# A change to a kernel

A Trainium2 kernel in raw Bass. Each change is traced through the code before it is run; then its result is given, and at the end why.

## The inputs

From the reference program:

~~~python
D_MODEL = 2048
BATCH = 1
SEQ = 256
DEPTH = 1
HEAD_DIM = 128
MIX_WIDTH = D_MODEL
N_HEADS = MIX_WIDTH // HEAD_DIM
N_HEADS_MOBA = N_HEADS // 2
N_HEADS_DIL = N_HEADS - N_HEADS_MOBA
W_MOBA = N_HEADS_MOBA * HEAD_DIM
W_DIL = N_HEADS_DIL * HEAD_DIM
QKV_SPLITS = (W_MOBA, 2 * W_MOBA, 3 * W_MOBA, 3 * W_MOBA + W_DIL, 3 * W_MOBA + 2 * W_DIL)
ROT_DIM = HEAD_DIM // 4
ROPE_THETA = 500000.0
MOBA_BLOCK = 256
MOBA_TOPK = 3
MOBA_QCHUNK = 32
DIL_PAIRS = ((128, 1), (512, 4), (2048, 16))
DIL_BLOCK = 128
D_FF = 4 * D_MODEL
CONV_WIDTH = 3
RMS_EPS = 1e-6
SCALE = HEAD_DIM ** -0.5
NEG = -1e30
kernel_name = 'hymba_moba_dilated_convffn_block'
_drawn_inputs = setup_inputs
def setup_inputs(seed: int = 0) -> dict:
    key = jax.random.key(seed)
    ks = jax.random.split(key, 14)
    f32 = jnp.float32
    def nrm(k, shape, scale):
        return jax.random.normal(k, shape, f32) * scale
    def gain(k, n):
        return 1.0 + 0.02 * jax.random.normal(k, (DEPTH, n), f32)
    return {
        'x': jax.random.normal(ks[0], (BATCH, SEQ, D_MODEL), f32),
        'positions': jnp.broadcast_to(jnp.arange(SEQ, dtype=jnp.int32), (BATCH, SEQ)),
        'attn_pre_g': gain(ks[1], D_MODEL),
        'w_qkv': nrm(ks[2], (DEPTH, D_MODEL, 3 * MIX_WIDTH), D_MODEL ** -0.5),
        'moba_out_g': gain(ks[3], W_MOBA),
        'dil_out_g': gain(ks[4], W_DIL),
        'w_o': nrm(ks[5], (DEPTH, MIX_WIDTH, D_MODEL), MIX_WIDTH ** -0.5),
        'attn_post_g': gain(ks[6], D_MODEL),
        'ffn_pre_g': gain(ks[7], D_MODEL),
        'w_gate': nrm(ks[8], (DEPTH, D_MODEL, D_FF), D_MODEL ** -0.5),
        'w_up': nrm(ks[9], (DEPTH, D_MODEL, D_FF), D_MODEL ** -0.5),
        'conv_w': nrm(ks[10], (DEPTH, CONV_WIDTH, D_FF), CONV_WIDTH ** -0.5),
        'conv_b': nrm(ks[11], (DEPTH, D_FF), 0.01),
        'w_down': nrm(ks[12], (DEPTH, D_FF, D_MODEL), D_FF ** -0.5),
        'ffn_post_g': gain(ks[13], D_MODEL),
    }
def setup_inputs(seed=0):
    import zlib
    import numpy as np
    out = dict(_drawn_inputs(seed))
    spreads = {}
    factors = {'moba_out_g': 17.632,
     'dil_out_g': 16.813,
     'attn_post_g': 3.406,
     'ffn_pre_g': 3.417,
     'conv_b': 24.02,
     'ffn_post_g': 16.659}
    for name, (base, spread) in spreads.items():
        noise = np.random.default_rng([zlib.crc32(name.encode()), seed]).standard_normal(out[name].shape)
        drawn = base * np.exp(spread * noise) if base else spread * noise
        out[name] = __import__('jax').numpy.asarray(drawn.astype(out[name].dtype))
    for name, factor in factors.items():
        out[name] = (out[name] * factor).astype(out[name].dtype)
    return out
~~~

## The kernel

This version passes the check below. Parts that the changes do not touch are left out, as marked.

~~~python
from contextlib import ExitStack
import concourse.bass as bass
from concourse import mybir
ALU = mybir.AluOpType
ACT = mybir.ActivationFunctionType
AX_X = mybir.AxisListType.X
F32 = mybir.dt.float32
F32R = mybir.dt.float32r
I32 = mybir.dt.int32
P = 128
SEQ = 256
D = 2048
DFF = 4 * D
DH = 128
HEADS = D // DH
# ... lines 16 to 18 left out
KT = D // P
FT = DFF // P
CHUNK = 512
CT = CHUNK // P
QUADS = HEADS // CT
CHUNKS_PER_GROUP = GROUP_W // CHUNK
UNIT = 1024
RING = 4
CHUNK_UNITS = KT // 2
QUAD_UNITS = 3 * CHUNK_UNITS
OUT_CHUNKS = D // CHUNK
O_START = QUADS * QUAD_UNITS
O_UNITS = OUT_CHUNKS * CHUNK_UNITS
F_START = O_START + O_UNITS
F_ITERS = DFF // CHUNK
# ... lines 34 to 48 left out
class Chain:
    def __init__(self, eng, sem):
        self.eng, self.sem, self.base, self.n = eng, sem, 0, 0
    def link(self, ins):
        ins.then_inc(self.sem, 1)
# ... lines 54 to 58 left out
    def enter(self, i, first, per_step):
        self.entry = self.base + self.n
        self.base = (i - first) * per_step + self.entry
        self.per_step, self.n = per_step, 0
# ... lines 63 to 69 stand in the diff
        def sb(name, shape, dt=F32):
            return ctx.enter_context(nc.sbuf_tensor(name, shape, dt))
        def sem(name):
            return ctx.enter_context(nc.semaphore(name))
# ... lines 74 to 79 left out
        hT_hi, hT_lo = hT[:, :, 0, :], hT[:, :, 1, :]
# ... lines 81 to 83 left out
        ident = sb("ident", [P, P])
        ones = sb("ones", [P, P])
        diag = sb("diag", [P, TT, P])
        post_g = sb("post_g", [P, D])
        ffn_g = sb("ffn_g", [P, D])
        cols = sb("cols", [P, 3 * KT])
# ... lines 90 to 107 left out
        KIB = 1024
# ... lines 109 to 113 left out
        def place(name, shape, dt=F32, at=None):
            if at is not None:
                plan["at"] = at
            size = 4
            for n in shape[1:]:
                size *= n
            t = nc.alloc_sbuf_tensor_at(name, shape, dt, offset=arena_at + plan["at"])
            plan["at"] += size
            assert plan["at"] <= ARENA, (name, plan["at"])
            return t
# ... lines 124 to 132 left out
        pT = place("pT", [P, KEYS])
        o_sq = place("o_sq", [P, SEQ])
        sq_sum = [place(f"sq_sum{g}", [P, SEQ]) for g in range(2)]
        shuffled = [place(f"shuffled{s}", [ROT, SEQ]) for s in range(2)]
        mask_t = place("mask_t", [P, 2, KEYS])
        count_t = place("count_t", [P, 2, KEYS])
        row_max = sb("row_max", [P, TT])
# ... lines 140 to 145 stand in the diff
        conv_acc = [place(f"conv_acc{s}", [P, SEQ]) for s in range(2)]
        act_g = place("act_g", [P, CT, SEQ])
        a_hi = [place(f"a_hi{s}", [P, 2, SEQ], F32R) for s in range(2)]
        a_lo = [place(f"a_lo{s}", [P, 2, SEQ], F32R) for s in range(2)]
        trash = place("trash", [P, TT, D], at=0)
        y_out = place("y_out", [P, TT, D], at=0)
        square_out = place("square_out", [P, TT * OUT_CHUNKS, CHUNK])
        angle = place("angle", [ROT, SEQ], at=48 * KIB)
# ... lines 154 to 173 stand in the diff
        s_used = sem("unit_used")
        s_xT = sem("resid_transposed")
        s_hT_hi = sem("hT_hi_ready")
        s_hT_lo = sem("hT_lo_ready")
# ... lines 178 to 195 left out
        s_max = sem("row_max_ready")
# ... lines 197 to 227 left out
        HALF = CHUNK_UNITS // 2
        o_units = ([(c, kp) for c in range(OUT_CHUNKS) for kp in range(HALF)]
# ... lines 230 to 237 stand in the diff
            return i * QUAD_UNITS + CHUNK_UNITS
        def k_done(i):
            return i * QUAD_UNITS + 2 * CHUNK_UNITS
        def v_done(i):
            return i * QUAD_UNITS + 3 * CHUNK_UNITS
        def y_done(c):
            return O_START + o_last[c] + 1
        def gate_done(i):
            return i * F_UNITS + (F_START + CHUNK_UNITS)
# ... lines 247 to 252 stand in the diff
        o_rows = w_o.rearrange("(k p) n -> p k n", p=P)
        gate_rows = w_gate.rearrange("(k p) n -> p k n", p=P)
# ... lines 255 to 258 left out
        def _(sp):
            def load(rnd, s, src, parts):
                wait_from(sp, s_lo, 4 * rnd + s - 3)
                dst = stage[s][:, :].rearrange("p (a n) -> p a n", a=parts)
                sp.dma_start(dst, src).then_inc(s_stage[s], 16)
# ... lines 264 to 277 stand in the diff
                sp.dma_start(cols[:, KT:2 * KT], ffn_pre_g).then_inc(s_const, 16)
                sp.dma_start(cols[:, 2 * KT:3 * KT], moba_dil_g).then_inc(s_const, 16)
# ... lines 280 to 301 stand in the diff
                         down_rows[:, bass.ds(i * 4 + 2 * (n // 4) + n % 2, 1),
                                   (n % 4 // 2) * UNIT:(n % 4 // 2 + 1) * UNIT], 1)
            for t in range(TT):
                for c in (0, 2):
                    sp.wait_ge(s_res, t * OUT_CHUNKS + c + 1)
                    sp.dma_start(out_rows[:, t, c * CHUNK:(c + 1) * CHUNK],
                                 y_out[:, t, c * CHUNK:(c + 1) * CHUNK]).then_inc(s_store, 16)
# ... lines 309 to 316 stand in the diff
            nc.scalar.activation(table_warm[:, :], ones[:, 0:1], ACT.Copy)
            def high_part(rnd, s):
                act.wait_ge(s_stage[s], 16 * (rnd + 1))
                wait_from(act, s_used, 4 * rnd + s - 3)
                nc.scalar.copy(w_hi[s][:, :], stage[s][:, :]).then_inc(s_hi, 1)
            def first_high_part():
# ... lines 323 to 333 stand in the diff
                nc.scalar.activation(trash[:, t, cs], resid[:, t, cs], ACT.Square,
                                     accum_out=x_sumsq[:, t, c:c + 1]).then_inc(s_sumsq, 1)
            def attend(i, n, at):
                for h in range(CT):
                    g = i * CT + (h - CT)
                    if n == at[h] + 4:
                        act.wait_ge(s_max, g + 1)
# ... lines 341 to 343 left out
                    if n == at[h] + 7:
                        act.wait_ge(s_pT, g + 1)
                        nc.scalar.copy(pT[:, :], bank[O_BANK][:, 0:KEYS]).then_inc(s_pT_out, 1)
                    if n == at[h] + 8:
                        act.wait_ge(s_pv, g + 1)
                        nc.scalar.copy(oT[:, bass.ds(g, 1), :],
                                       bank[O_BANK][:, 0:SEQ]).then_inc(s_o_out, 1)
# ... lines 351 to 353 left out
            def v_rows(i):
                act.wait_ge(s_used, v_done(i))
                for t in range(TT):
                    nc.scalar.activation(V[:, t, :], bank[V_BANK + t][:, :], ACT.Copy,
                                         scale=rms_row[:, t:t + 1]).then_inc(s_v_out, 1)
            def mix_high(half):
# ... lines 360 to 371 stand in the diff
                            high_part(0, 1)
                            high_part(0, 2)
                        if 1 <= n < KT // 2:
# ... lines 375 to 384 stand in the diff
                        continue
                    high_part(i * (QUAD_UNITS // RING) + n // RING, n % RING)
# ... lines 387 to 389 left out
                    if isinstance(i, int) and n in (10, 14):
# ... lines 391 to 424 left out
            def gate_cross_out(i, n):
# ... lines 426 to 431 left out
                nc.scalar.copy(gate_cross[j % 2][:, :],
                               bank[GATE_BANKS[j]][:, SEQ:2 * SEQ]).then_inc(s_gate_cross, 1)
            def up_cross_out(i, n):
# ... lines 435 to 440 left out
                nc.scalar.copy(up_cross[j % 2][:, :],
                               bank[UP_BANKS[j]][:, SEQ:2 * SEQ]).then_inc(s_up_cross, 1)
            def ffn_gelu(i, n):
# ... lines 444 to 447 left out
                act.wait_ge(s_conv, i * CT + j + 1)
                nc.scalar.activation(act_g[:, j, :], conv_acc[j % 2][:, :],
# ... lines 450 to 456 stand in the diff
                    high_parts_ahead(n + 2, n + 3)
                if n > KT // 2 + 1:
                    high_parts_ahead(n, n + 1)
                if 1 <= n <= 6:
                    t, k = ((0, 2), (0, 3), (1, 0), (1, 1), (1, 2), (1, 3))[n - 1]
                    act.wait_ge(s_resid, (k + 1, OUT_CHUNKS + k + 2)[t])
                    residual_sumsq(t, k)
# ... lines 464 to 474 left out
            def down(i):
                for n in range(D_UNITS):
                    if n % 4 == 0:
                        kk = n // 4
# ... lines 479 to 482 left out
                        nc.scalar.copy(a_hi[kk][:, :, :],
                                       aT[:, bass.ds(i * 4 + 2 * kk, 2), :]).then_inc(s_a_hi, 1)
# ... lines 485 to 506 left out
        def _(pool):
            chain = Chain(pool, s_pool)
            nc.gpsimd.memset(ones[:, :], 1.0).then_inc(s_ones, 1)
# ... lines 510 to 557 left out
            def scale_gelu(i, j):
                pool.wait_ge(s_gelu, i * CT + j + 1)
                nc.gpsimd.tensor_tensor(act_g[:, j, :], act_g[:, j, :], rms_bc[:, :],
                                        ALU.mult).then_inc(s_gelu_rms, 1)
# ... lines 562 to 568 left out
        def _(dve):
            chain = Chain(dve, s_dve)
            def low_part(rnd, s):
                dve.wait_ge(s_hi, 4 * rnd + s + 1)
                wait_from(dve, s_used, 4 * rnd + s - 3)
                nc.vector.tensor_tensor(w_lo[s][:, :], stage[s][:, :], w_hi[s][:, :].bitcast(F32),
                                        ALU.subtract).then_inc(s_lo, 1)
            def first_low_part():
                dve.wait_ge(s_hi_first, 1)
                nc.vector.tensor_tensor(w_lo[0][:, 0:CHUNK], stage[0][:, 0:CHUNK],
                                        w_hi[0][:, 0:CHUNK].bitcast(F32), ALU.subtract).then_inc(s_lo_first, 1)
# ... lines 580 to 591 stand in the diff
                chain.link(nc.vector.tensor_reduce(sumsq[:, t0:t1], parts[:, t0:t1, :], AX_X, ALU.add))
                chain.settle()
            def mean_square_of(t):
                nc.vector.tensor_scalar(var[:, t:t + 1], sumsq[:, t:t + 1], 1.0 / D, EPS,
                                        ALU.mult, ALU.add).then_inc(s_var, 1)
            def mean_square(width):
                nc.vector.tensor_scalar(var[:, :], sumsq[:, :], 1.0 / width, EPS,
                                        ALU.mult, ALU.add).then_inc(s_var, 1)
            def diagonals(k, factor=rms_row):
                dve.wait_ge(s_rms, k + 1)
                for t in range(TT):
                    nc.vector.tensor_scalar(diag[:, t, :], ident[:, :], factor[:, t:t + 1], None,
                                            ALU.mult).then_inc(s_diag, 1)
# ... lines 605 to 611 stand in the diff
                chain.settle()
                chain.link(nc.vector.tensor_scalar(angle[:, :], turns[:, :], rope_c[:, 0:1], None, ALU.mult))
                chain.settle()
                chain.link(nc.vector.tensor_scalar(turns[:, :], angle[:, :], 0.15915494309189535, ROUND_MAGIC,
                                                   ALU.mult, ALU.add))
                chain.settle()
                chain.link(nc.vector.tensor_scalar(turns[:, :], turns[:, :], ROUND_MAGIC, None, ALU.subtract))
# ... lines 619 to 624 left out
            def sine_inputs():
# ... lines 626 to 630 left out
                nc.vector.tensor_scalar(cos_arg[:, :], cos_arg[:, :], -1.0, 1.5707963267948966,
                                        ALU.mult, ALU.add).then_inc(s_angle, 1)
            def sign_sines():
                dve.wait_ge(s_sin, 2)
                nc.vector.tensor_scalar(rope_sin[:, :], rope_sin[:, :], rope_c[:, 1:2], None,
                                        ALU.mult).then_inc(s_table, 1)
            def attend(i, n, at, group):
                for h in range(CT):
                    g = i * CT + (h - CT)
                    if n == at[h] + 4:
# ... lines 641 to 648 left out
                        nc.vector.tensor_scalar(neg_max[:, :], row_max[:, :], -SCALE, None,
                                                ALU.mult).then_inc(s_max, 1)
                    if n == at[h] + 5:
# ... lines 652 to 662 left out
                        for t, (a, b) in enumerate(((0, P), (P, KEYS))):
                            nc.vector.tensor_scalar(probs[:, a:b], probs[:, a:b], rden[:, t:t + 1], None,
                                                    ALU.mult).then_inc(s_prob, 1)
            def take_head(i, part, h):
                t, b, done, left = ((qT, Q_BANK, q_done, s_q_out), (kT, K_BANK, k_done, s_k_out))[part]
                dve.wait_ge(s_used, done(i))
                wait_from(dve, s_score, i * CT + (h - CT + 1)
                          if not (isinstance(i, int) and i == 0) else 0)
                nc.vector.tensor_tensor(t[:, h, :], bank[b + h // 2][:, (h % 2) * SEQ:(h % 2 + 1) * SEQ],
                                        rms_bc[:, :], ALU.mult).then_inc(left, 1)
                dve.wait_ge(left, i * CT + h + 1)
                idx = i * (2 * CT) + part * CT + h
                wait_from(dve, s_rope, idx - 1 if not (isinstance(i, int) and i == 0 and part == 0 and h < 2)
                          else 0)
# ... lines 677 to 683 stand in the diff
                                        ALU.mult, ALU.add).then_inc(s_var, 1)
            def mix_heads(half):
                for k in range(half * CT, (half + 1) * CT):
                    nc.vector.scalar_tensor_tensor(out=oT[:, k, :], in0=oT[:, k, :],
                                                   scalar=cols[:, 2 * KT + k:2 * KT + k + 1],
                                                   in1=group_bc[:, :], op0=ALU.mult,
                                                   op1=ALU.mult).then_inc(s_mix, 1)
            def mix_low(half):
                dve.wait_ge(s_mix_hi, half + 1)
                sl = slice(half * CT, (half + 1) * CT)
                nc.vector.tensor_tensor(mixT_lo[:, sl, :], oT[:, sl, :], mixT_hi[:, sl, :].bitcast(F32),
                                        ALU.subtract).then_inc(s_mix_lo, 1)
            def quad(i):
                first = isinstance(i, int) and i == 0
# ... lines 698 to 704 stand in the diff
                    if first and n == 0:
                        first_low_part()
                    if first and n == 1:
                        low_part(0, 1)
                        low_part(0, 2)
                    if first and 1 <= n < KT // 2:
                        low_part((n + 2) // RING, (n + 2) % RING)
                    if not first or n > KT // 2 + 1:
                        low_part(i * (QUAD_UNITS // RING) + n // RING, n % RING)
                    if first and n == 4:
                        angles()
                    if first and n == 6:
# ... lines 717 to 731 stand in the diff
                        group_stats(0)
                        diagonals(1, group_row)
                    if last and n in (7, 10):
                        mix_heads((n - 7) // 3)
                    if last and n in (10, 14):
                        mix_low((n - 10) // 4)
# ... lines 738 to 744 stand in the diff
            quad(0)
            dve.wait_ge(s_const, 16 * 5)
            with dve.Fori(1, QUADS - 1) as i:
                chain.enter(i, 1, 6 * CT)
                quad(i)
            chain.leave(QUADS - 2)
            quad(QUADS - 1)
            def take_y(c, t, k):
# ... lines 753 to 767 stand in the diff
                if m in (GROUP_AT + 6, GROUP_AT + 7):
                    mix_low(m - GROUP_AT - 4)
# ... lines 770 to 773 left out
            def add_y(c, t, a=0, b=CHUNK):
                cs = slice(c * CHUNK + a, c * CHUNK + b)
                nc.vector.scalar_tensor_tensor(out=resid[:, t, cs], in0=y_gain[:, t, cs],
                                               scalar=rms_row[:, t:t + 1], in1=resid[:, t, cs],
                                               op0=ALU.mult, op1=ALU.add).then_inc(s_resid, 1)
# ... lines 779 to 798 left out
            def take_gate(i, n):
# ... lines 800 to 822 left out
                nc.vector.scalar_tensor_tensor(out=acc[:, 2:SEQ], in0=gate[:, 0:SEQ - 2], scalar=col(0),
                                               in1=acc[:, 2:SEQ], op0=ALU.mult, op1=ALU.add).then_inc(s_conv, 1)
            def take_up(i, n):
# ... lines 826 to 837 left out
                nc.vector.tensor_tensor(aT[:, bass.ds(f, 1), :], up_sum[:, :],
                                        act_g[:, j, :], ALU.mult).then_inc(s_up_out, 1)
            for n in range(F_UNITS):
                if n < KT // 2:
                    if n == 7:
# ... lines 843 to 850 stand in the diff
                        add_y(1, 1)
                    if n == 1:
# ... lines 853 to 875 left out
            def down(i):
                for n in range(D_UNITS):
                    if n % 4 == 0:
                        kk = n // 4
                        dve.wait_ge(s_a_hi, i * 2 + kk + 1)
                        nc.vector.tensor_tensor(a_lo[kk][:, :, :], aT[:, bass.ds(i * 4 + 2 * kk, 2), :],
                                                a_hi[kk][:, :, :].bitcast(F32), ALU.subtract).then_inc(s_a_lo, 1)
# ... lines 883 to 889 left out
            def take_down(b):
                t, cs = b // OUT_CHUNKS, slice(b % OUT_CHUNKS * CHUNK, (b % OUT_CHUNKS + 1) * CHUNK)
                nc.vector.tensor_tensor(y_out[:, t, cs], bank[b][:, :], ffn_g[:, cs],
                                        ALU.mult).then_inc(s_d_out, 1)
            def finish_rows(t):
# ... lines 895 to 904 left out
                for c in range(OUT_CHUNKS):
                    cs = slice(c * CHUNK, (c + 1) * CHUNK)
# ... lines 907 to 925 stand in the diff
            def broadcast(k, b):
                pe.wait_ge(s_diag, (k + 1) * TT)
                for t in range(TT):
                    ins = nc.tensor.matmul(bank[b][:, t * P:(t + 1) * P], ones[:, :], diag[:, t, :],
                                           start=True, stop=True)
                ins.then_inc(s_bc, 1)
            def column_unit(rnd, s, kp, first_bank, opening=False):
                if not opening:
                    pe.wait_ge(s_lo, 4 * rnd + s + 1)
                for kk in range(2):
                    k = 2 * kp + kk
                    if opening:
                        pe.wait_ge(s_hT_lo, kk + 1)
                        pe.wait_ge((s_lo_first, s_lo)[kk], 1)
                    for j in range(CT):
                        o = bank[first_bank + j // 2][:, (j % 2) * SEQ:(j % 2 + 1) * SEQ]
                        w = slice(kk * CHUNK + j * P, kk * CHUNK + (j + 1) * P)
                        nc.tensor.matmul(o, w_hi[s][:, w], hT_lo[:, k, :], start=(k == 0 and j % 2 == 0),
                                         stop=False, skip_group_check=True)
                        nc.tensor.matmul(o, w_hi[s][:, w], hT_hi[:, k, :], start=False,
                                         stop=False, skip_group_check=True)
# ... lines 947 to 956 stand in the diff
                            nc.tensor.matmul(bank[banks[j]][:, :], w_hi[s][:, w], hT[:, k, :, :],
                                             start=(k == 0), stop=False, skip_group_check=True)
                        for j in range(j0, j0 + 2):
                            w = slice(kk * CHUNK + j * P, kk * CHUNK + (j + 1) * P)
                            ins = nc.tensor.matmul(bank[banks[j]][:, SEQ:2 * SEQ], w_lo[s][:, w],
                                                   hT_hi[:, k, :], start=False, stop=(k == KT - 1),
                                                   skip_group_check=True)
                ins.then_inc(s_used, 1)
            def row_unit(rnd, s, kp, banks, hi, lo, last, tiles=range(TT)):
                pe.wait_ge(s_lo, 4 * rnd + s + 1)
                for kk in range(2):
                    k = 2 * kp + kk
                    w = slice(kk * CHUNK, (kk + 1) * CHUNK)
                    for t in tiles:
# ... lines 971 to 976 left out
                        ins = nc.tensor.matmul(o, hi[:, k, ts], w_hi[s][:, w], start=False, stop=last and kk == 1,
                                               skip_group_check=True)
                if TT - 1 in tiles:
                    ins.then_inc(s_used, 1)
                return ins
            def group_squares(g):
                pe.wait_ge(s_sq_sum, (g + 1) * GROUP_HEADS + 2)
                for t in range(TT):
                    ins = nc.tensor.matmul(bank[O_BANK][:, SSQ_COL + t:SSQ_COL + t + 1],
                                           sq_sum[g][:, t * P:(t + 1) * P], ones[:, 0:1],
                                           start=True, stop=True)
                ins.then_inc(s_ssq, 1)
            def attend(i, n, at):
                for h in range(CT):
# ... lines 991 to 1000 left out
                    if n == at[h] + 5:
                        pe.wait_ge(s_o_out, 2 * g + 2)
                for h in range(CT):
# ... lines 1004 to 1009 stand in the diff
                                         stop=True).then_inc(s_score, 1)
                    if n == at[h] + 3:
                        pe.wait_ge(s_prob, 2 * g + 2)
                        for j in range(3):
                            ins = nc.tensor.transpose(bank[O_BANK][:, j * P:(j + 1) * P],
# ... lines 1015 to 1023 stand in the diff
                for n in range(QUAD_UNITS):
                    rnd, s, kp = i * (QUAD_UNITS // RING) + n // RING, n % RING, n % CHUNK_UNITS
                    if first and 0 < n < KT // 2:
                        pe.wait_ge(s_hT_lo, 2 * n + 2)
                    if not first and n == 0:
                        pe.wait_ge(s_q_out, i * CT)
                    if not first and n == CHUNK_UNITS:
                        pe.wait_ge(s_k_out, i * CT)
                    if n == 2 * CHUNK_UNITS:
                        if first:
                            pe.wait_ge(s_hT_lo, KT)
                        else:
                            pe.wait_ge(s_v_out, i * TT)
                    if n < 2 * CHUNK_UNITS:
                        column_unit(rnd, s, kp, (Q_BANK, K_BANK)[n // CHUNK_UNITS],
# ... lines 1039 to 1049 stand in the diff
                    if last and n == 2:
                        broadcast(1, O_BANK)
                    if last and n == 3:
                        pe.wait_ge(s_bc_copied, 2)
                    if not first:
# ... lines 1055 to 1064 stand in the diff
            pe.wait_ge(s_mix_lo, 2)
            pe.wait_ge(s_q_out, QUADS * CT)
            for m, (c, kp) in enumerate(o_units[:-HALF]):
                if m == 4:
                    pe.wait_ge(s_k_out, QUADS * CT)
                if m == 8:
                    pe.wait_ge(s_v_out, QUADS * TT)
# ... lines 1072 to 1083 left out
            for t in range(TT):
                for m in range(O_UNITS - HALF, O_UNITS):
                    c, kp = o_units[m]
                    ins = row_unit((O_START + m) // RING, m % RING, kp, 2 * c, mixT_hi, mixT_lo,
                                   m == o_last[c], (t,))
                if t == 0:
                    ins.then_inc(s_y_first, 1)
# ... lines 1091 to 1106 stand in the diff
                    if first and n == CHUNK_UNITS:
                        pe.wait_ge(s_hT_lo, 2 * KT)
                        pe.wait_ge(s_bc_copied, 4)
# ... lines 1110 to 1116 stand in the diff
                        transpose_updated(n + 2)
                    if first and n == 6:
                        broadcast(3, S_BANK)
            ffn(0)
            with pe.Fori(1, F_ITERS) as i:
                ffn(i)
            def down_rows_of(n, t, first, cols=range(2)):
                kk, half, s, k = n // 4, n % 4 // 2, n % RING, n % 2
                ts = slice(t * P, (t + 1) * P)
                for a, w in ((a_lo, w_hi), (a_hi, w_lo), (a_hi, w_hi)):
                    for c in cols:
                        ins = nc.tensor.matmul(
# ... lines 1129 to 1132 left out
            def down(i):
                first = isinstance(i, int) and i == 0
                for n in range(D_UNITS):
                    kk = n // 4
                    if n % 4 == 0:
                        pe.wait_ge(s_a_lo, i * 2 + kk + 1)
# ... lines 1139 to 1143 left out
                    for t in range(TT):
                        ins = down_rows_of(n, t, first)
                    ins.then_inc(s_used, 1)
# ... lines 1147 to 1150 left out
            for n in range(RING):
                pe.wait_ge(s_a_lo, i * 2 + 1)
                pe.wait_ge(s_lo, i * D_UNITS + (D_START + n + 1))
                for t in range(TT):
                    ins = down_rows_of(n, t, False)
                ins.then_inc(s_used, 1)
            for t in range(TT):
                for half in range(2):
                    for c in range(2):
                        for n in (RING + 2 * half, RING + 2 * half + 1):
# ... lines 1161 to 1163 left out
                            ins = down_rows_of(n, t, False, (c,))
                        ins.then_inc(s_down, 1)
# ... lines 1166 to 1168 left out
def _shape_constants():
# ... lines 1170 to 1180 left out
    return np.eye(P, dtype=np.float32), mask, count.astype(np.float32), rope
def kernel(x, positions, attn_pre_g, w_qkv, moba_out_g, dil_out_g, w_o, attn_post_g,
           ffn_pre_g, w_gate, w_up, conv_w, conv_b, w_down, ffn_post_g):
    import numpy as np
    import concourse.bacc as bacc
    from concourse.bass_utils import run_bass_kernel_spmd
    identity, mask, count, rope = _shape_constants()
# ... lines 1188 to 1193 stand in the diff
        "moba_dil_g": np.concatenate([_columns(moba_out_g), _columns(dil_out_g)], axis=1),
        "w_o": np.asarray(w_o)[0],
        "attn_post_g": np.asarray(attn_post_g),
        "ffn_pre_g": _columns(ffn_pre_g),
        "w_gate": np.asarray(w_gate)[0],
        "w_up": np.asarray(w_up)[0],
# ... lines 1200 to 1214 left out
~~~

## The check

Each version is built for the chip and then run in the instruction-level simulator with its race detector on. The run must end, and the outputs must be finite and agree with the reference within bounds. A version can fail by a data race, a semaphore race, a deadlock, NaN or inf, wrong values, a read of memory that it has not written, or a refusal by the build. The simulator fills memory that was never written with NaN and refuses most reads of bytes that still belong to an earlier tile. The race detector takes semaphore waits and drains, with what follows from them, as order. Queue order serves between TensorE's matmuls and transposes, except in the row-tile case below; on another engine it does not order a compute instruction's write after an earlier compute instruction's read, whatever the distance. It also counts as data races, when nothing orders them, two engines on one PSUM bank and 32-partition quadrant, reads included; two matmuls from different row tiles of one tiling mode into one bank and quadrant; and two Pool instructions in which different Q7 cores both read or both write the same 16 partitions, the cores being counted from each operand's start partition. A wait on an engine's compute instruction covers its earlier compute instructions. Most reads of SBUF or PSUM bytes last written under another tensor's name are refused, padding included.

## Change 1, to the kernel above

~~~diff
--- before.py
+++ after.py
@@ -63,7 +63,7 @@
     def leave(self, steps):
         assert self.n == self.per_step, (self.n, self.per_step)
         self.base, self.n = self.entry + steps * self.per_step, 0
-def layer_kernel(nc, x, positions, attn_pre_g, w_qkv, moba_dil_g, w_o, attn_post_g, ffn_pre_g,
+def layer_kernel(nc, x, x_cols, positions, attn_pre_g, w_qkv, moba_dil_g, w_o, attn_post_g, ffn_pre_g,
                  w_gate, w_up, conv, w_down, ffn_post_g, identity, score_mask, key_count,
                  rope_cols, out):
     with ExitStack() as ctx:
@@ -140,6 +140,7 @@
         neg_max = sb("neg_max", [P, TT])
         den = sb("den", [P, TT])
         rden = sb("rden", [P, TT])
+        xT = place("xT", [P, KT, SEQ], at=16 * KIB)
         y_gain = place("y_gain", [P, TT, D], at=48 * KIB)
         aT = place("aT", [P, FT, SEQ], at=0)
         gates = [place(f"gate{s}", [P, SEQ]) for s in range(2)]
@@ -154,20 +155,26 @@
         turns = place("turns", [ROT, SEQ])
         cos_arg = place("cos_arg", [ROT, SEQ])
         pos_i = place("pos_i", [ROT, SEQ], I32)
-        X_PARTS, WARM_UP = 4, 10
+        X_PARTS, WARM_UP = 4, 15
+        XT_AT = (0, 2, 4, 8, 12, KT)
         table_warm = sb("table_warm", [P, 1])
         psum = ctx.enter_context(nc.psum_tensor("psum", [P, 8 * CHUNK], F32))
         bank = [psum[:, b * CHUNK:(b + 1) * CHUNK] for b in range(8)]
         Q_BANK, K_BANK, V_BANK, S_BANK, O_BANK = 0, 2, 4, 6, 7
         GATE_BANKS, UP_BANKS = (0, 1, 4, 5), (2, 3, 6, 7)
         SSQ_COL = KEYS
+        def rows_bank(b, kk):
+            return bank[UP_BANKS[kk if b == 0 else (b + 1) % 4]]
         s_x = [sem(f"x_loaded{q}") for q in range(X_PARTS)]
+        s_x_cols = [sem(f"x_columns_loaded{q}") for q in range(len(XT_AT) - 1)]
         s_hi_first = sem("first_w_hi_half_ready")
         s_lo_first = sem("first_w_lo_half_ready")
-        s_boot = sem("boot_consts_loaded")
+        s_boot = sem("first_gains_loaded")
+        s_ident = sem("identity_loaded")
         s_const = sem("consts_loaded")
         s_rope_in = sem("rope_inputs_loaded")
-        s_gain = sem("gain_rows_loaded")
+        s_post_g = sem("post_gain_rows_loaded")
+        s_ffn_g = sem("ffn_gain_rows_loaded")
         s_stage = [sem(f"stage_full{s}") for s in range(RING)]
         s_hi = sem("w_hi_ready")
         s_lo = sem("w_lo_ready")
@@ -230,8 +237,8 @@
                    + [(c, kp) for c in range(OUT_CHUNKS) for kp in range(HALF, CHUNK_UNITS)])
         o_last = {c: max(m for m, (cc, _) in enumerate(o_units) if cc == c) for c in range(OUT_CHUNKS)}
         ATTEND_AT = (0, 4, 8, 12)
-        ATTEND_TAIL = (-4, -1, 2, 4)
-        GROUP_AT = 10
+        ATTEND_TAIL = (-4, -2, 1, 3)
+        GROUP_AT = 9
         LAST_CHUNK_AT = (OUT_CHUNKS - 1) * HALF
         GROUP_B_AT = OUT_CHUNKS * HALF
         def q_done(i):
@@ -247,6 +254,7 @@
         def up_done(i):
             return i * F_UNITS + (F_START + F_UNITS)
         DOWN_DONE = D_START + D_ITERS * D_UNITS
+        x_col_rows = x_cols.rearrange("(k p) t -> p k t", p=P)
         x_rows = x.rearrange("(t p) d -> p t d", p=P)
         out_rows = out.rearrange("(t p) d -> p t d", p=P)
         qkv_rows = w_qkv.rearrange("(k p) n -> p k n", p=P)
@@ -264,14 +272,20 @@
             def load_x(q):
                 cs = slice(q * (D // X_PARTS), (q + 1) * (D // X_PARTS))
                 sp.dma_start(resid[:, :, cs], x_rows[:, :, cs]).then_inc(s_x[q], 16)
+            def load_x_cols(q):
+                ks = slice(XT_AT[q], XT_AT[q + 1])
+                sp.dma_start(xT[:, ks, :], x_col_rows[:, ks, :]).then_inc(s_x_cols[q], 16)
             def load_quad(i):
                 for part in range(3):
                     col = (i // CHUNKS_PER_GROUP) * (3 * GROUP_W) + part * GROUP_W \
                         + (i % CHUNKS_PER_GROUP) * CHUNK
                     for kp in range(CHUNK_UNITS):
                         n = part * CHUNK_UNITS + kp
-                        if isinstance(i, int) and i == 0 and n < X_PARTS:
-                            load_x(n)
+                        if isinstance(i, int) and i == 0:
+                            if n < len(XT_AT) - 1:
+                                load_x_cols(n)
+                            if 6 <= n < 6 + X_PARTS:
+                                load_x(n - 6)
                         load(i * (QUAD_UNITS // RING) + n // RING, n % RING,
                              qkv_rows[:, 2 * kp:2 * kp + 2, bass.ds(col, CHUNK)], 2)
             def load_constants():
@@ -280,22 +294,25 @@
                 sp.dma_start(conv_c[:, :, :], conv).then_inc(s_const, 16)
                 sp.dma_start(mask_t[:, :, :], score_mask.rearrange("g p k -> p g k")).then_inc(s_const, 16)
                 sp.dma_start(count_t[:, :, :], key_count.rearrange("g p k -> p g k")).then_inc(s_const, 16)
-                sp.dma_start(post_g[:, :], attn_post_g.to_broadcast((P, D))).then_inc(s_gain, 16)
-                sp.dma_start(ffn_g[:, :], ffn_post_g.to_broadcast((P, D))).then_inc(s_gain, 16)
             load_quad(0)
             load_constants()
             with sp.Fori(1, QUADS - 1) as i:
                 load_quad(i)
+            sp.dma_start(post_g[:, :], attn_post_g.to_broadcast((P, D))).then_inc(s_post_g, 16)
             load_quad(QUADS - 1)
             for m, (c, kp) in enumerate(o_units):
                 load((O_START + m) // RING, m % RING,
                      o_rows[:, 2 * kp:2 * kp + 2, c * CHUNK:(c + 1) * CHUNK], 2)
-            with sp.Fori(0, F_ITERS) as i:
+            def load_ffn(i):
                 for n in range(F_UNITS):
                     rows = gate_rows if n < CHUNK_UNITS else up_rows
                     kp = n % CHUNK_UNITS
                     load(i * (F_UNITS // RING) + F_START // RING + n // RING, n % RING,
                          rows[:, 2 * kp:2 * kp + 2, bass.ds(i * CHUNK, CHUNK)], 2)
+            load_ffn(0)
+            sp.dma_start(ffn_g[:, :], ffn_post_g.to_broadcast((P, D))).then_inc(s_ffn_g, 16)
+            with sp.Fori(1, F_ITERS) as i:
+                load_ffn(i)
             with sp.Fori(0, D_ITERS) as i:
                 for n in range(D_UNITS):
                     load(i * (D_UNITS // RING) + D_START // RING + n // RING, n % RING,
@@ -309,8 +326,8 @@
             sp.wait_ge(s_store, 16 * OUT_CHUNKS * TT)
         @block.scalar
         def _(act):
-            act.dma_start(ident[:, :], identity).then_inc(s_boot, 16)
             act.dma_start(cols[:, 0:KT], attn_pre_g).then_inc(s_boot, 16)
+            act.dma_start(ident[:, :], identity).then_inc(s_ident, 16)
             act.dma_start(pos_i[:, :], positions.to_broadcast((ROT, SEQ))).then_inc(s_rope_in, 16)
             act.dma_start(rope_c[:, :], rope_cols).then_inc(s_rope_in, 16)
             act.wait_ge(s_ones, 1)
@@ -323,11 +340,18 @@
                 act.wait_ge(s_stage[0], 16)
                 nc.scalar.copy(w_hi[0][:, 0:CHUNK], stage[0][:, 0:CHUNK]).then_inc(s_hi_first, 1)
                 nc.scalar.copy(w_hi[0][:, CHUNK:UNIT], stage[0][:, CHUNK:UNIT]).then_inc(s_hi, 1)
-            def residual_high(b, done, gain):
-                act.wait_ge(s_xT, done + b + 1)
+            def x_part(k):
+                return max(q for q in range(len(XT_AT) - 1) if XT_AT[q] <= k)
+            def input_high(b):
+                act.wait_ge(s_x_cols[x_part(2 * b)], 16)
+                for k in (2 * b, 2 * b + 1):
+                    nc.scalar.activation(hT_hi[:, k, :], xT[:, k, :], ACT.Copy,
+                                         scale=cols[:, k:k + 1]).then_inc(s_hT_hi, 1)
+            def residual_high(b, gain):
+                act.wait_ge(s_xT, b + 1)
                 for kk in range(2):
                     k = 2 * b + kk
-                    nc.scalar.activation(hT_hi[:, k, :], bank[UP_BANKS[b % 4]][:, kk * SEQ:(kk + 1) * SEQ],
+                    nc.scalar.activation(hT_hi[:, k, :], rows_bank(b, kk)[:, kk * SEQ:(kk + 1) * SEQ],
                                          ACT.Copy, scale=cols[:, gain + k:gain + k + 1]).then_inc(s_hT_hi, 1)
             def residual_sumsq(t, c):
                 cs = slice(c * CHUNK, (c + 1) * CHUNK)
@@ -360,12 +384,12 @@
                 act.wait_ge(s_mix, (half + 1) * CT)
                 nc.scalar.copy(mixT_hi[:, half * CT:(half + 1) * CT, :],
                                oT[:, half * CT:(half + 1) * CT, :]).then_inc(s_mix_hi, 1)
-            act.wait_ge(s_boot, 16 * 2)
+            act.wait_ge(s_boot, 16)
             def quad(i):
                 for n in range(QUAD_UNITS):
                     if isinstance(i, int) and i == 0:
                         if n < KT // 2:
-                            residual_high(n, 0, 0)
+                            input_high(n)
                         if n == 0:
                             first_high_part()
                         if n == 1:
@@ -375,10 +399,11 @@
                             high_part((n + 2) // RING, (n + 2) % RING)
                         if n > KT // 2 + 1:
                             high_part(n // RING, n % RING)
-                        if 1 <= n <= KT // 2:
-                            act.wait_ge(s_x[(n - 1) // 2], 16)
-                            residual_sumsq((n - 1) % 2, (n - 1) // 2)
-                        if n == 9:
+                        if 7 <= n < 7 + X_PARTS:
+                            act.wait_ge(s_x[n - 7], 16)
+                            residual_sumsq(0, n - 7)
+                            residual_sumsq(1, n - 7)
+                        if n == 12:
                             act.wait_ge(s_angle, 1)
                             nc.scalar.activation(rope_sin[:, :], angle[:, :], ACT.Sin).then_inc(s_sin, 1)
                             nc.scalar.activation(rope_cos[:, :], cos_arg[:, :], ACT.Sin).then_inc(s_sin, 1)
@@ -450,7 +475,7 @@
                                      ACT.Gelu_apprx_tanh).then_inc(s_gelu, 1)
             for n in range(F_UNITS):
                 if n < KT // 2:
-                    residual_high(n, KT // 2, KT)
+                    residual_high(n, KT)
                 if n == 1:
                     high_parts_ahead(RING - 1, RING)
                 if 2 <= n < KT // 2:
@@ -580,12 +605,18 @@
                 dve.wait_ge(s_hi, 1)
                 nc.vector.tensor_tensor(w_lo[0][:, CHUNK:UNIT], stage[0][:, CHUNK:UNIT],
                                         w_hi[0][:, CHUNK:UNIT].bitcast(F32), ALU.subtract).then_inc(s_lo, 1)
+            def input_low(b):
+                for k in (2 * b, 2 * b + 1):
+                    dve.wait_ge(s_hT_hi, k + 1)
+                    nc.vector.scalar_tensor_tensor(
+                        out=hT_lo[:, k, :], in0=xT[:, k, :], scalar=cols[:, k:k + 1],
+                        in1=hT_hi[:, k, :].bitcast(F32), op0=ALU.mult, op1=ALU.subtract).then_inc(s_hT_lo, 1)
             def residual_low(b, done, gain):
-                dve.wait_ge(s_hT_hi, done + 2 * b + 2)
                 for kk in range(2):
                     k = 2 * b + kk
+                    dve.wait_ge(s_hT_hi, done + (k if b == 0 else 2 * b + 1) + 1)
                     nc.vector.scalar_tensor_tensor(
-                        out=hT_lo[:, k, :], in0=bank[UP_BANKS[b % 4]][:, kk * SEQ:(kk + 1) * SEQ],
+                        out=hT_lo[:, k, :], in0=rows_bank(b, kk)[:, kk * SEQ:(kk + 1) * SEQ],
                         scalar=cols[:, gain + k:gain + k + 1], in1=hT_hi[:, k, :].bitcast(F32),
                         op0=ALU.mult, op1=ALU.subtract).then_inc(s_hT_lo, 1)
             def add_up(parts, t0=0, t1=TT):
@@ -605,7 +636,8 @@
             def keep_broadcast(k, dst, b):
                 dve.wait_ge(s_bc, k + 1)
                 nc.vector.tensor_copy(dst[:, :], bank[b][:, 0:SEQ]).then_inc(s_bc_copied, 1)
-            dve.wait_ge(s_boot, 16 * 2)
+            dve.wait_ge(s_boot, 16)
+            dve.wait_ge(s_ident, 16)
             def angles():
                 dve.wait_ge(s_rope_in, 32)
                 chain.link(nc.vector.tensor_copy(turns[:, :], pos_i[:, :]))
@@ -677,7 +709,7 @@
                 nc.vector.tensor_copy(wait_carrier[:, :], t[0:ROT, h, 0:1])
                 nc.vector.stream_shuffle(shuffled[h % 2][:, :], t[0:ROT, h, :],
                                          [(c + ROT // 2) % ROT for c in range(ROT)]).then_inc(s_shuf, 1)
-            Q_AT, K_AT = (12, 13, 14, 18), (19, 20, 21, 22)
+            Q_AT, Q_AT_FIRST, K_AT = (12, 13, 14, 18), (15, 16, 17, 18), (19, 20, 21, 22)
             def group_stats(g):
                 dve.wait_ge(s_ssq, g + 1)
                 nc.vector.tensor_scalar(var[:, :], bank[O_BANK][:, SSQ_COL:SSQ_COL + TT], 1.0 / GROUP_W, EPS,
@@ -698,7 +730,7 @@
                 last = isinstance(i, int) and i == QUADS - 1
                 for n in range(QUAD_UNITS):
                     if first and n < KT // 2:
-                        residual_low(n, 0, 0)
+                        input_low(n)
                     if last and n == 6:
                         keep_broadcast(1, group_bc, O_BANK)
                         dve.wait_ge(s_bc_copied, 2)
@@ -717,15 +749,15 @@
                         reduced_angles()
                     if first and n == 8:
                         sine_inputs()
+                    if first and n == 14:
+                        sign_sines()
                     if first and n == 11:
-                        sign_sines()
-                    if first and n == 9:
                         dve.wait_ge(s_sumsq, TT * OUT_CHUNKS)
                         add_up(x_sumsq)
                         mean_square(D)
-                    if first and n == 10:
+                    if first and n == 12:
                         diagonals(0)
-                    if first and n == 12:
+                    if first and n == 14:
                         keep_broadcast(0, rms_bc, S_BANK)
                         dve.wait_ge(s_bc_copied, 1)
                     if last and n == 4:
@@ -738,7 +770,7 @@
                     if not first:
                         attend(i, n, ATTEND_AT, 1 if last else 0)
                     for h in range(CT):
-                        if n == Q_AT[h]:
+                        if n == (Q_AT_FIRST if first else Q_AT)[h]:
                             take_head(i, 0, h)
                         if n == K_AT[h]:
                             take_head(i, 1, h)
@@ -753,15 +785,16 @@
                 dve.wait_ge(s_y_sq, k + 1)
                 nc.vector.tensor_tensor(y_gain[:, t, c * CHUNK:(c + 1) * CHUNK], bank[2 * c + t][:, :],
                                         post_g[:, c * CHUNK:(c + 1) * CHUNK], ALU.mult).then_inc(s_y_out, 1)
-            dve.wait_ge(s_gain, 32)
+            dve.wait_ge(s_post_g, 16)
             for m in range(O_UNITS):
+                if m == GROUP_AT + 4:
+                    group_stats(1)
                 if m == GROUP_AT + 5:
                     keep_broadcast(2, group_bc, S_BANK)
                     dve.wait_ge(s_bc_copied, 3)
                 low_part((O_START + m) // RING, m % RING)
                 attend(QUADS, m, ATTEND_TAIL, 1)
                 if m == GROUP_AT + 4:
-                    group_stats(1)
                     diagonals(2, group_row)
                 if m in (GROUP_AT + 5, GROUP_AT + 6):
                     mix_heads(m - GROUP_AT - 3)
@@ -843,8 +876,8 @@
                         dve.wait_ge(s_sumsq, 2 * TT * OUT_CHUNKS)
                         add_up(x_sumsq)
                         mean_square(D)
+                        diagonals(5)
                         low_part((F_START + n + 2) // RING, (n + 2) % RING)
-                        diagonals(5)
                     residual_low(n, KT, KT)
                     if n == 0:
                         low_part(F_START // RING, 1)
@@ -907,19 +940,23 @@
                     nc.vector.scalar_tensor_tensor(out=y_out[:, t, cs], in0=y_out[:, t, cs],
                                                    scalar=rms_row[:, t:t + 1], in1=resid[:, t, cs],
                                                    op0=ALU.mult, op1=ALU.add).then_inc(s_res, 1)
+            dve.wait_ge(s_ffn_g, 16)
             for t in range(TT):
                 finish_rows(t)
         @block.tensor
         def _(pe):
+            def stay_warm(products):
+                for _ in range(products):
+                    nc.tensor.matmul(bank[V_BANK + 1][:, 0:P], ones[:, :], ones[:, :], start=True, stop=True)
             def transpose_rows(b, t):
                 for kk in range(2):
                     k = 2 * b + kk
-                    ins = nc.tensor.transpose(bank[UP_BANKS[b % 4]][:, kk * SEQ + t * P:kk * SEQ + (t + 1) * P],
+                    ins = nc.tensor.transpose(rows_bank(b, kk)[:, kk * SEQ + t * P:kk * SEQ + (t + 1) * P],
                                               resid[:, t, k * P:(k + 1) * P], ident[:, :])
                 return ins
-            def transpose_residual(b, b_done):
-                if b >= 4:
-                    pe.wait_ge(s_hT_lo, b_done + 2 * (b - 4) + 2)
+            def transpose_residual(b):
+                if b >= 3:
+                    pe.wait_ge(s_hT_lo, KT + 2 * max(b - 4, 0) + 2)
                 for t in range(TT):
                     ins = transpose_rows(b, t)
                 ins.then_inc(s_xT, 1)
@@ -947,10 +984,12 @@
                         ins = nc.tensor.matmul(o, w_lo[s][:, w], hT_hi[:, k, :], start=False,
                                                stop=(k == KT - 1), skip_group_check=True)
                 ins.then_inc(s_used, 1)
-            def split_unit(rnd, s, kp, banks):
+            def split_unit(rnd, s, kp, banks, opening=False):
                 pe.wait_ge(s_lo, 4 * rnd + s + 1)
                 for kk in range(2):
                     k = 2 * kp + kk
+                    if opening:
+                        pe.wait_ge(s_hT_lo, KT + k + 1)
                     for j0 in range(0, CT, 2):
                         for j in range(j0, j0 + 2):
                             w = slice(kk * CHUNK + j * P, kk * CHUNK + (j + 1) * P)
@@ -1004,6 +1043,8 @@
                     g = i * CT + (h - CT)
                     if n == at[h]:
                         pe.wait_ge(s_rope, i * (2 * CT) + (h - CT + 1))
+                        if isinstance(i, int) and i == QUADS:
+                            pe.wait_ge(s_max, g)
                         o = bank[S_BANK]
                         nc.tensor.matmul(o[:, 0:P], qT[:, h, 0:P], kT[:, h, 0:P], start=True, stop=True)
                         nc.tensor.matmul(o[:, P:KEYS], qT[:, h, P:SEQ], kT[:, h, :], start=True,
@@ -1015,9 +1056,7 @@
                                                       probs[:, j * P:(j + 1) * P], ident[:, :])
                         ins.then_inc(s_pT, 1)
             pe.wait_ge(s_ones, 1)
-            for _n in range(WARM_UP):
-                nc.tensor.matmul(bank[V_BANK + 1][:, 0:P], ones[:, :], ones[:, :], start=True, stop=True)
-            pe.wait_ge(s_boot, 16 * 2)
+            stay_warm(WARM_UP)
             def quad(i):
                 first = isinstance(i, int) and i == 0
                 last = isinstance(i, int) and i == QUADS - 1
@@ -1039,11 +1078,7 @@
                                     first and n == 0)
                     else:
                         row_unit(rnd, s, kp, V_BANK, hT_hi, hT_lo, kp == CHUNK_UNITS - 1)
-                    if first and n < 6:
-                        if n % 2 == 0:
-                            pe.wait_ge(s_x[n // 2 + 1], 16)
-                        transpose_residual(n + 2, 0)
-                    if first and n == 9:
+                    if first and n == 11:
                         broadcast(0, S_BANK)
                     if last and n == 0:
                         group_squares(0)
@@ -1055,10 +1090,8 @@
                         attend(i, n, ATTEND_AT)
                     if last:
                         attend(QUADS, n - QUAD_UNITS, ATTEND_TAIL)
-            pe.wait_ge(s_x[0], 16)
-            for b in range(2):
-                transpose_residual(b, 0)
             quad(0)
+            pe.wait_ge(s_ident, 16)
             with pe.Fori(1, QUADS - 1) as i:
                 quad(i)
             quad(QUADS - 1)
@@ -1091,16 +1124,18 @@
             pe.wait_ge(s_resid, 1)
             for b in range(2):
                 transpose_rows(b, 0)
+            stay_warm(7)
             for b in range(2):
                 pe.wait_ge(s_resid, OUT_CHUNKS + 1 + b)
                 transpose_rows(b, 1).then_inc(s_xT, 1)
+            stay_warm(4)
             def transpose_updated(b):
                 pe.wait_ge(s_resid, OUT_CHUNKS + b // 2 + 2)
-                transpose_residual(b, KT)
+                transpose_residual(b)
             def ffn(i):
                 first = isinstance(i, int) and i == 0
                 for n in range(F_UNITS):
-                    if first and n < KT // 2:
+                    if first and 0 < n < KT // 2:
                         pe.wait_ge(s_hT_lo, KT + 2 * n + 2)
                     if not first and n == 0:
                         pe.wait_ge(s_gate_out, i * CT)
@@ -1110,7 +1145,8 @@
                     if not first and n == CHUNK_UNITS:
                         pe.wait_ge(s_up_sum, i * CT)
                     split_unit(i * (F_UNITS // RING) + F_START // RING + n // RING, n % RING,
-                               n % CHUNK_UNITS, (GATE_BANKS, UP_BANKS)[n // CHUNK_UNITS])
+                               n % CHUNK_UNITS, (GATE_BANKS, UP_BANKS)[n // CHUNK_UNITS],
+                               first and n == 0)
                     if first and n < 6:
                         if n == 0:
                             pe.wait_ge(s_y_out, OUT_CHUNKS * TT)
@@ -1188,6 +1224,7 @@
     conv = np.concatenate([np.asarray(conv_w)[0], np.asarray(conv_b)], axis=0)
     arrays = {
         "x": np.asarray(x).reshape(SEQ, D),
+        "x_cols": np.asarray(x).reshape(SEQ, D).T,
         "positions": np.asarray(positions).reshape(1, SEQ),
         "attn_pre_g": _columns(attn_pre_g),
         "w_qkv": np.asarray(w_qkv)[0],
~~~

### Trace

1. Inventory, in diff order.
- Signature: new DRAM input `x_cols`.
- `xT` placed at 16 KiB, 16*256*4 = 16 KiB, so 16..32 KiB.
- `WARM_UP` 15, `XT_AT`, `rows_bank`; semaphores `s_x_cols`, `s_ident`, `s_post_g`, `s_ffn_g`; `s_boot` now counts one DMA.
- `ATTEND_TAIL` (-4,-2,1,3), `GROUP_AT` 9.
- SP: `load_x_cols` at n 0..4, `load_x` at n 6..9, gain rows moved, FFN iteration 0 peeled.
- ACT: `input_high`; sums of squares at n 7..10; Sin at 12.
- DVE: `input_low`; statistics at 11, diagonals at 12, broadcast copy at 14, Q heads at 15..18; `group_stats(1)` and `diagonals(5)` earlier; late wait on `s_ffn_g`.
- PE: `stay_warm` on bank 5, `rows_bank` targets, an `s_max` wait before tail scores, `opening` in `split_unit`, first transposes removed.
- Host: `x_cols` array.

2. Who writes `xT` before its reads? `x_cols` is [2048, 256], viewed `p k t`, five DMAs over k 0-1, 2-3, 4-7, 8-11, 12-15. `input_high(b)` waits `s_x_cols[x_part(2 * b)]`: b=0 part 0, b=1 part 1, b=2,3 part 2, b=4,5 part 3, b=6,7 part 4. Each pair lies inside its part. `input_low` waits `s_hT_hi` k+1, which follows ACT's wait. The gains: ACT and DVE both wait `s_boot` 16, and one DMA now increments it. Closed.

3. Does anything else use bytes 16..32 KiB while `xT` is live? `trash` ends at 16 KiB, `angle` starts at 48 KiB. `mask_t` and `count_t` are DMAed after load n=23, whose wait is `s_lo` 20; DVE passed all `input_low` calls by n=7. Q heads wait `s_used` 8, and PE unit 7 waits `s_hT_lo` 16, which covers ACT and DVE reads. The offsets of lines 124 to 132 are left out, but such late writers are ordered. `plan["at"]` is reset by `y_gain` at 48 KiB, so nothing shifts.

4. Are operands legal? The ACT copy reads SBUF with a [P,1] scale. `scalar_tensor_tensor` reads `xT` and `hT_hi`, both from partition 0, so the quadrants agree as the Trainium skill's VectorE page asks. Closed.

5. Quad 0 for deadlock. SP's `x_cols` part 4 is issued after load 3, which waits for nothing. At ACT n=7, `high_part` of unit 9 needs load 9 (`s_lo` 6) and `s_used` 6, both reachable; `s_x[3]` is issued before load 9. DVE n=11 waits `s_sumsq` 8, given by ACT n=10, whose `high_part(10)` needs `s_used` 7. PE n=11 issues `broadcast(0)` and needs the diagonals of DVE n=12, behind `low_part(12)` needing `s_used` 9: done. DVE n=14 needs ACT's Sin at 12 (inputs from DVE 6 and 8) and PE's broadcast. Heads start at 15, after `rms_bc`. The producer of `s_rms` is left out.

6. PE without `s_ident` in quad 0: only matmuls with `ones`, `hT` and `diag` run there; DVE waits `s_ident` before building `diag`. PE waits before quad 1, where `transpose` reads `ident`. Closed.

7. Tail attention, S_BANK reuse. Score g=13 is issued at n=22, one unit before head 12's `s_prob` wait at n=23. `pe.wait_ge(s_max, g)` asks for 13, so head 12's maximum. DVE does that at m=0, behind `low_part` of unit 96, needing `s_used` 93, i.e. quad 3 unit 20: done. `s_hi` 97 needs ACT's `high_part` of unit 96, same bound. An ACT `v_rows(3)` placed before it would wait `s_used` 96 and close a cycle; that placement is left out. Whether DVE's maximum is the last read of S_BANK lies in lines 341 to 343 and 641 to 648, also left out.

8. Remaining tail. m=1: `s_o_out` 26 comes from ACT m=4, needing `s_used` 97; then head 13's `s_prob` 28 from DVE m=3; then score 14 with `s_max` 14 from DVE m=2. m=3: score 15 needs `s_max` 15, DVE m=5, unit 101 needing `s_used` 98. m=6: head 15's `s_prob` 32 from DVE m=8, `s_used` 101. m=8: `s_o_out` 32 from ACT m=11, `s_used` 104. No printed cycle. K heads at 19..22 precede their scores at 20, 22, m=1 and m=3.

9. Group norm. DVE m=13 reads `s_ssq` before `low_part`, m=14 keeps broadcast 2 before `low_part(14)`, so it needs only `s_used` of unit 9. `mix_low` at 15 and 16 is ready for units from m=16 (`s_used` 109). PE's half is left out. Nothing printed breaks.

10. `rows_bank`: b=0 uses banks 2 and 3, b=1 bank 6, then 7, 2, 3, 6, 7, 2. Reuse waits: b=3 and b=4 wait KT+2 (b=0 done), b=5 KT+4, b=6 KT+6, b=7 KT+8. Each equals the former owner's completion. For b=0 DVE reads bank 2 after KT+1 while ACT reads bank 3, so there is no collision; for later b DVE waits 2b+2. `broadcast(3, S_BANK)` at n=6: bank 6 last held b=5, finished by the n=5 wait. `s_xT` now starts at 0, and `b + 1` matches.

11. Does a b=1 transpose strike `y` in bank 6, c=3 t=0, or `stay_warm(7)` strike bank 5, c=2 t=1? Both follow `s_resid` 1, the first `add_y`, which needs row 0's statistics over all four chunks. That covers ACT's square of (3,0). The DVE reads are `take_y(3,0)` and `take_y(2,1)`; their place before `add_y` is in lines 770 to 773 and 779 to 798, left out. Chunk 2 finished at m=27, and `take_y` naturally precedes `add_y` on DVE; this is the riskiest point. Bank 7 is guarded by `s_y_out` 8.

12. `opening` split unit: waits KT+1 and KT+2 per k; gate banks 0,1,4,5 are started by k=0. `stay_warm(4)` precedes that on the same PE queue, so its data is overwritten by `start`.

13. Gain rows: `post_g` is waited before the output loop. `ffn_g` is read by `take_down`; the wait stands just before `finish_rows`, the likely caller, whose lines 895 to 904 are left out. SP's peel keeps the unit numbers: `load_ffn(0)` then 1..F_ITERS. `diagonals(5)` before `low_part` only delays a later unit; `s_sumsq` 16 comes from ACT n≤6.

14. Weighing: no printed line yields a fault. The riskiest accesses are bank 6 and bank 5 after `s_resid` 1, closed by `pe.wait_ge(s_resid, 1)` if `take_y` precedes `add_y`; next is the S_BANK reuse closed by `pe.wait_ge(s_max, g)`. If something fails, a data race there is likeliest. The forecast is a pass.

Verdict before the run: it passes the check (chance of passing: 71 in 100).

### Result

The version passed the check.

## Why change 1 passed

A near version failed with a data race:

~~~text
PsumBankConflict: PSUM bank conflict (core 0): DVE READ(psum) and the earlier Activation READ(psum) both use PSUM bank 6, partitions 0-31, and nothing orders them: the earlier instruction is Activation instruction #269 and engine DVE is only synchronized with Activation instructions through #268.
Prior Instruction I-1366 : ACT Activation out=[dt.float32r@hT_set+1536:[[8192, 128], [1, 256]]] in=[dt.float32@psum_set+3328:[[4096, 128], [1, 256]], 0, dt.float32@cols_set+19:[[48, 128], [1, 1]], 0] func=ActivationFunctionType.Copy  update:S[hT_hi_ready]++1
[cut]
~~~

From that version to this one:

~~~diff
--- before.py
+++ after.py
@@ -615,5 +615,5 @@
                 for kk in range(2):
                     k = 2 * b + kk
-                    dve.wait_ge(s_hT_hi, done + k + 1)
+                    dve.wait_ge(s_hT_hi, done + (k if b == 0 else 2 * b + 1) + 1)
                     nc.vector.scalar_tensor_tensor(
                         out=hT_lo[:, k, :], in0=rows_bank(b, kk)[:, kk * SEQ:(kk + 1) * SEQ],
~~~

The tightest place is the residual transpose, where ACT writes `hT_hi` and DVE computes `hT_lo` from the same PSUM data. `rows_bank` gives b=0 one bank per half, 2 and 3. From b=1 on, both halves share one bank: k=2 and k=3 both sit in bank 6.

The line that keeps it right is `dve.wait_ge(s_hT_hi, done + (k if b == 0 else 2 * b + 1) + 1)`. For b=0 DVE may start on bank 2 after KT+1 while ACT still reads bank 3. For b=1 it waits KT+4, so ACT has left bank 6.

The near version waited `done + k + 1` throughout. At k=2 that is KT+3, met while ACT's k=3 read is still open. Its message fits: the ACT input at psum+3328 is 6*512+256, the second half of bank 6; `cols_set+19` is KT+3; DVE is synchronized only through #268, one instruction short of #269. The DVE read is likely that of k=2.

The deciding rule is that two engines may not be in one PSUM bank and quadrant unordered, reads included. It comes from the check and the message, and the Trainium skill's PSUM page agrees, with ScalarE and VectorE reads measured to collide.

On a chip. No chip run of this version is shown, and a pass in the simulator leaves that open.

The trace in hindsight. The forecast was right. Step 10 decided it: it recounted the banks as 2 and 3, then 6, 7, 2, 3, 6, 7, 2, and closed both the b=0 case ("so there is no collision") and later b with the 2b+2 wait. That is the place the near version broke, though step 14 ranked other accesses as riskier.



Steps 3, 5, 7, 9, 11 and 13 rested partly on left-out lines; step 11 guessed that `take_y` precedes `add_y`, and step 13 guessed the caller of `take_down`. The pass shows that none of these fails under the check: no race on banks 5 and 6, no cycle through the tail's `s_max` wait, no early read of `ffn_g`.

To carry over. When a change lets one engine start on half of a tile pair as soon as the other engine has finished that half, check whether both halves lie in one PSUM bank and quadrant; if so, let the wait cover the other engine's reads of both halves, since two unordered reads of one bank and quadrant also conflict.
